# A change to a kernel

A Trainium2 kernel in raw Bass. Each change is traced through the code before it is run; then its result is given, and at the end why.

## The inputs

From the reference program:

~~~python
D_MODEL = 1024
BATCH = 1
SEQ = 2048
DEPTH = 1
N_MIXERS = 3
D_FF = 4 * D_MODEL
RMS_EPS = 1e-6
NEG_INF = -1e30
NUM_BUCKETS = 32
REL_MAX_DISTANCE = 2048
DA_HEAD_DIM = 64
DA_HEADS = D_MODEL // (2 * DA_HEAD_DIM)
DA_Q_BLOCK = 128
LRU_WIDTH = D_MODEL
LRU_BLOCK_WIDTH = 256
LRU_BLOCKS = LRU_WIDTH // LRU_BLOCK_WIDTH
CONV_WIDTH = 4
LRU_C = 8.0
DIL_HEAD_DIM = 64
DIL_HEADS = D_MODEL // DIL_HEAD_DIM
DIL_PATTERNS = ((128, 1), (512, 4), (2048, 16))
DIL_GROUPS = len(DIL_PATTERNS)
BAND_BLOCK = 128
N_BIAS_COLS = 2 * DA_HEADS
kernel_name = 'hybrid_diffattn_rglru_dilated_adaln'
_drawn_inputs = setup_inputs
def setup_inputs(seed: int = 0) -> dict:
    key = jax.random.key(seed)
    ks = iter(jax.random.split(key, 40))
    n_a = len(range(0, DEPTH, N_MIXERS))
    n_b = len(range(1, DEPTH, N_MIXERS))
    n_c = len(range(2, DEPTH, N_MIXERS))
    D, W = D_MODEL, LRU_WIDTH
    def nrm(shape, scale):
        return jax.random.normal(next(ks), shape, jnp.float32) * scale
    def gain(shape):
        return 1.0 + nrm(shape, 0.05)
    inp = {}
    inp['x'] = nrm((BATCH, SEQ, D), 1.0)
    inp['c'] = nrm((BATCH, D), 1.0)
    inp['rel_bias'] = nrm((NUM_BUCKETS, N_BIAS_COLS), 0.5)
    inp['w_ada'] = nrm((DEPTH, D, 6 * D), 0.5 * D ** -0.5)
    inp['b_ada'] = nrm((DEPTH, 6 * D), 0.02)
    inp['norm_mix'] = gain((DEPTH, D))
    inp['norm_mlp'] = gain((DEPTH, D))
    inp['mlp_w1'] = nrm((DEPTH, D, D_FF), D ** -0.5)
    inp['mlp_w2'] = nrm((DEPTH, D_FF, D), D_FF ** -0.5)
    inp['da_w_qkv'] = nrm((n_a, D, 3 * D), D ** -0.5)
    inp['da_w_o'] = nrm((n_a, D, D), D ** -0.5)
    inp['da_q_gain'] = gain((n_a, DA_HEAD_DIM))
    inp['da_k_gain'] = gain((n_a, DA_HEAD_DIM))
    inp['da_lam_q1'] = nrm((n_a, DA_HEAD_DIM), 0.1)
    inp['da_lam_k1'] = nrm((n_a, DA_HEAD_DIM), 0.1)
    inp['da_lam_q2'] = nrm((n_a, DA_HEAD_DIM), 0.1)
    inp['da_lam_k2'] = nrm((n_a, DA_HEAD_DIM), 0.1)
    inp['da_sub_gain'] = gain((n_a, 2 * DA_HEAD_DIM))
    inp['lru_w_in'] = nrm((n_b, D, 2 * W), D ** -0.5)
    inp['lru_conv_w'] = nrm((n_b, CONV_WIDTH, W), CONV_WIDTH ** -0.5)
    inp['lru_conv_b'] = nrm((n_b, W), 0.02)
    inp['lru_w_x'] = nrm((n_b, LRU_BLOCKS, LRU_BLOCK_WIDTH, LRU_BLOCK_WIDTH), LRU_BLOCK_WIDTH ** -0.5)
    inp['lru_b_x'] = nrm((n_b, W), 0.02)
    inp['lru_w_a'] = nrm((n_b, LRU_BLOCKS, LRU_BLOCK_WIDTH, LRU_BLOCK_WIDTH), LRU_BLOCK_WIDTH ** -0.5)
    inp['lru_b_a'] = nrm((n_b, W), 0.02)
    a_c = jax.random.uniform(next(ks), (n_b, W), jnp.float32, minval=0.9, maxval=0.999)
    a0 = a_c ** (1.0 / LRU_C)
    inp['lru_a_param'] = jnp.log(a0) - jnp.log1p(-a0)
    inp['lru_w_out'] = nrm((n_b, W, D), W ** -0.5)
    inp['dil_w_qkv'] = nrm((n_c, D, DIL_GROUPS * 3 * D), D ** -0.5)
    inp['dil_w_o'] = nrm((n_c, D, D), D ** -0.5)
    inp['dil_q_gain'] = gain((n_c, DIL_HEAD_DIM))
    inp['dil_k_gain'] = gain((n_c, DIL_HEAD_DIM))
    return inp
def setup_inputs(seed=0):
    import zlib
    import numpy as np
    out = dict(_drawn_inputs(seed))
    spreads = {}
    factors = {'norm_mix': 8.0,
     'da_q_gain': 8.0,
     'da_k_gain': 8.0,
     'da_lam_q1': 8.0,
     'da_lam_k1': 28.46,
     'da_lam_q2': 8.0,
     'da_lam_k2': 8.0,
     'da_sub_gain': 4.732,
     'norm_mlp': 3.26}
    for name, (base, spread) in spreads.items():
        noise = np.random.default_rng([zlib.crc32(name.encode()), seed]).standard_normal(out[name].shape)
        drawn = base * np.exp(spread * noise) if base else spread * noise
        out[name] = __import__('jax').numpy.asarray(drawn.astype(out[name].dtype))
    for name, factor in factors.items():
        out[name] = (out[name] * factor).astype(out[name].dtype)
    return out
~~~

## The kernel

This version passes the check below. Parts that the changes do not touch are left out, as marked.

~~~python
import math
from contextlib import ExitStack
import concourse.bass as bass
import numpy as np
from concourse import mybir
F32 = mybir.dt.float32
F32R = mybir.dt.float32r
ALU = mybir.AluOpType
ACT = mybir.ActivationFunctionType
AX_X = mybir.AxisListType.X
P = 128
D = 1024
S = 2048
F = 4 * D
DB = D // P
TB = S // P
HD = 64
HEADS = D // (2 * HD)
BANK = 512
SUPER = S // BANK
# ... lines 21 to 37 left out
class Scratch:
    def __init__(self, nc):
        def dram(name, shape):
            return nc.dram_tensor(name, shape, F32, kind="Internal").ap()
        self.bias_row = dram("bias_row", (2 * HEADS, DIAG))
        self.qk_hi = dram("qk_hi", (2 * HEADS, P, S))
        self.qk_lo = dram("qk_lo", (2 * HEADS, P, S))
        self.v_hi = dram("v_hi", (HEADS, P, TB, P))
        self.v_lo = dram("v_lo", (HEADS, P, TB, P))
        self.o_t = dram("o_t", (HEADS, P, S))
        self.l_sum = dram("l_sum", (P, TB, HEADS))
# ... lines 49 to 57 left out
        def sb(name, shape, dt=F32):
# ... lines 59 to 91 left out
def modulate(nc, ins, keep, scr, over):
    ADA_N = 256
    CHUNKS = 2 * D // ADA_N
    CJ = ADA_N // P
    ht_hi, ht_lo = over.ht_hi, over.ht_lo
    with ExitStack() as ctx:
        def sb(name, shape, dt=F32):
# ... lines 99 to 112 left out
        rel = sb("rel", [BUCKETS + 1, 2 * HEADS])
        hot = sb("hot", [BUCKETS + 1, DIAG])
        row = sb("row", [2 * HEADS, DIAG])
        ps_mod = pb("ps_mod", [P, 2 * DB])
        ps_row = pb("ps_row", [2 * HEADS, BANK])
# ... lines 118 to 147 left out
        with nc.Block() as block:
# ... lines 149 to 185 left out
            def _(act):
# ... lines 187 to 209 left out
                for g in range(SUPER):
                    for d in range(DB):
                        if d == DB // 2 and g + 1 < SUPER:
# ... lines 213 to 223 left out
                    if g + 2 < SUPER:
                        load_x(g + 2)
            @block.vector
            def _(dve):
# ... lines 228 to 270 left out
                for g in range(SUPER):
                    for d in range(DB):
                        if d == DB // 2 and g + 1 < SUPER:
# ... lines 274 to 283 left out
            def _(pe):
# ... lines 285 to 290 left out
                def transposes(g):
                    pe.wait_ge(x_n, 4 * g + 4)
                    for d in range(DB):
                        n = DB * g + d
                        if n >= 4:
                            pe.wait_ge(h_f, n - 3)
                        for t in range(4):
                            mm = nc.tensor.transpose(ps_t[n % 4][:, t * P:(t + 1) * P], x_of[g % 2][:, t, d * P:(d + 1) * P],
                                                     keep.ident[:])
                        mm.then_inc(x_t, 1)
# ... lines 301 to 312 left out
                for g in range(SUPER):
                    transposes(g)
def project(nc, ins, keep, scr, over):
    ht_hi, ht_lo, w_raw, w_in = over.ht_hi, over.ht_lo, over.w_raw, over.w_in
    ADA0 = 2 * DB
    with ExitStack() as ctx:
        def sb(name, shape, dt=F32):
# ... lines 320 to 363 left out
        with nc.Block() as block:
            def split_hi(act, c, first=False):
                for b in range(DB):
                    act.wait_ge(w_in[b], c * 16 + 16)
                    if not first and b < DB - 1:
                        act.wait_ge(w_free, (c - 1) * (DB - 1) + b + 1)
                    elif not first:
                        act.wait_ge(mm_ok, c * TB)
                    nc.scalar.copy(w_hi[:, b], w_raw[:, b]).then_inc(w_hi_ok, 1)
            def split_lo(dve, c):
                for b in range(DB):
                    dve.wait_ge(w_hi_ok, c * DB + b + 1)
                    nc.vector.tensor_tensor(w_lo[:, b], w_raw[:, b], f32(w_hi[:, b]),
                                            ALU.subtract).then_inc(w_lo_ok, 1)
# ... lines 378 to 433 left out
            def _(act):
                split_hi(act, 0, first=True)
# ... lines 436 to 458 left out
            def _(dve):
                split_lo(dve, 0)
                with dve.Fori(0, QK) as c:
                    for t in range(TB):
                        n = c * TB + t
                        if t == TB - 1:
                            split_lo(dve, c + 1)
                        dve.wait_ge(sq_ok, n + 1)
                        nc.vector.tensor_reduce(st[:, t % 2, 0], sq[:, t % 2].rearrange("p (g d) -> p g d", d=HD), AX_X,
                                                ALU.add).then_inc(ss_ok, 1)
                        dve.wait_ge(sd_ok, n + 1)
                        nc.vector.reciprocal(st[:, t % 2, 1], st[:, t % 2, 1]).then_inc(ri_ok, 1)
                        dve.wait_ge(ri_ok, n + 1)
                        dve.wait_ge(t_ok, n + 1)
                        nc.vector.tensor_tensor(qn[:, t % 2].rearrange("p (g d) -> p g d", d=HD),
                                                ps[t % 4][:].rearrange("p (g d) -> p g d", d=HD),
                                                st[:, t % 2, 1].rearrange("p (g b) -> p g b", b=1).to_broadcast([P, 8, HD]),
                                                ALU.mult).then_inc(ps_free, 1)
                for v in range(V):
                    for t in range(TB):
                        if v < V - 1 and t == TB - 1:
                            split_lo(dve, QK + v + 1)
                        j = v * TB + t
                        dve.wait_ge(ada_in[j % 2], 16 * (j // 2 + 1))
                        if j >= 2:
                            dve.wait_ge(ada_part, j - 1)
                        weighted_rows(nc, dve, keep, acc[:, j % 2], ada[:, j % 2], acc_ok, j)
                        dve.wait_ge(v_hi_ok, v * TB + t + 1)
                        nc.vector.tensor_tensor(p_lo[:, t % 2], ps[t % 4][:], f32(p_hi[:, t % 2]),
                                                ALU.subtract).then_inc(ps_free, 1)
                dve.wait_ge(ada_part, V * TB)
                nc.vector.tensor_tensor(keep.mod[:, ADA0:6 * DB], ps_mod[:], keep.b_ada[:, ADA0:6 * DB], ALU.add
                                        ).then_inc(mod_ok, 1)
                dve.wait_ge(mod_ok, 1)
                nc.vector.scalar_tensor_tensor(out=keep.affine[:, 1, :], in0=keep.mod[:, 4 * DB:5 * DB], scalar=1.0,
                                               in1=keep.norm_gain[:, 1, :], op0=ALU.add, op1=ALU.mult)
            @block.tensor
            def _(pe):
                def product(c, t):
                    n = c * TB + t
                    pe.wait_ge(ps_free, n + 1)
                    tok = slice(t * P, (t + 1) * P)
                    for b in range(DB):
                        if t == 0:
                            pe.wait_ge(w_lo_ok, c * DB + b + 1)
                        nc.tensor.matmul(ps[t % 4][:], ht_hi[:, b, tok], w_hi[:, b], start=(b == 0), stop=False)
                        nc.tensor.matmul(ps[t % 4][:], ht_hi[:, b, tok], w_lo[:, b], start=False, stop=False)
                        mm = nc.tensor.matmul(ps[t % 4][:], ht_lo[:, b, tok], w_hi[:, b], start=False, stop=(b == DB - 1))
                        if t == TB - 1 and b < DB - 1:
                            mm.then_inc(w_free, 1)
                    mm.then_inc(mm_ok, 1)
                def transposes(c, t, order):
                    n = c * TB + t
                    pe.wait_ge(ps_free, n + 5)
                    pe.wait_ge(qt_ok, n + 1)
                    for k in range(4):
                        mm = nc.tensor.transpose(pst[t % 2][:, k * P:(k + 1) * P], qn[:, t % 2, k * P:(k + 1) * P],
                                                 order[:])
                    mm.then_inc(t_ok, 1)
                product(0, 0)
                for first, order in ((0, keep.mirror), (QK // 2, keep.ident)):
                    with pe.Fori(first, first + QK // 2) as c:
                        for t in range(1, TB):
                            product(c, t)
                            transposes(c, t - 1, order)
                        product(c + 1, 0)
                        transposes(c, TB - 1, order)
                for n in range(V * TB):
                    if n:
                        product(QK + n // TB, n % TB)
                    pe.wait_ge(acc_ok, (n + 1) * DB)
                    nc.tensor.matmul(ps_mod[:, n:n + 1], acc[:, n % 2], keep.one[:], start=True, stop=True).then_inc(ada_part, 1)
def attend(nc, keep, scr):
    UNIT = 2 * BANK
    STEPS = TB
    SLOTS = 5
    WAYS = 2
    def keys(i):
        return (i + 1) * P
    def units(i):
        return -(-keys(i) // UNIT)
    def groups(i):
        return -(-keys(i) // BANK)
    def units_before(i):
        return sum(2 * units(k) for k in range(i))
    def groups_before(i):
        return sum(groups(k) for k in range(i))
    def pv_before(s):
        return sum(k + 1 for k in range(s))
# ... lines 548 to 556 stand in the diff
        c = i % 4
        slot = (pv_before(i // 4) + g) % SLOTS
        return t[:, slot, 0:w // P, c * P:(c + 1) * P]
    with ExitStack() as ctx:
        def sb(name, shape, dt=F32):
            return ctx.enter_context(nc.sbuf_tensor(name, shape, dt))
        def pb(name, shape):
            return ctx.enter_context(nc.psum_tensor(name, shape, F32))
        def sem(name):
            return ctx.enter_context(nc.semaphore(name))
        q_st = sb("q_st", [P, 2, S], F32R)
        k_hi = sb("k_hi", [P, 2, S], F32R)
        k_lo = sb("k_lo", [P, 2, S], F32R)
        v_hi = sb("v_hi_sb", [P, TB, P], F32R)
        v_lo = sb("v_lo_sb", [P, TB, P], F32R)
        bias = sb("bias", [P, 2, S])
        sc = sb("sc", [P, 2, 2, S])
        p_hi = sb("pt_hi", [P, SLOTS, 4, BANK], F32R)
        p_lo = sb("pt_lo", [P, SLOTS, 4, BANK], F32R)
        tf = sb("tf", [P, 2, BANK])
        o_sb = sb("o_sb", [P, 2, BANK])
        low = sb("low", [P, 2, 2, 2])
        den = sb("den", [P, 2, TB])
        coef = sb("coef", [P, 2])
        dens = sb("dens", [P, TB, HEADS])
        ps_s = pb("ps_s", [P, 2, UNIT])
        ps_t = [pb(f"ps_u{i}", [P, BANK]) for i in range(3)]
        ps_o = pb("ps_o", [P, BANK])
        q_in = [sem(f"q_in{c}") for c in range(SUPER)]
        k_in = [sem(f"k_in{c}") for c in range(SUPER)]
        v_in = [sem(f"v_in{c}") for c in range(SUPER)]
        b_in = [sem(f"b_in{c}") for c in range(SUPER)]
        s_ok = sem("s_ok")
        a_ok = sem("a_ok")
        e_ok = sem("e_ok")
        rec_ok = sem("rec_ok")
        coef_ok = sem("coef_ok")
        c_ok = sem("c_ok")
        t_ok = sem("tt_ok")
        even_hi = sem("even_hi")
        even_lo = sem("even_lo")
        odd_hi = sem("odd_hi")
        odd_lo = sem("odd_lo")
        pv_ok = sem("pv_ok")
        o_ok = sem("o_ok")
        o_out = [sem(f"o_out{i}") for i in range(2)]
# ... lines 603 to 620 stand in the diff
            return None if last else (h + 1, 0)
        with nc.Block() as block:
            @block.sync
            def _(sp):
                halves = (slice(0, HD), slice(HD, P))
                def part(src, i, c):
                    return src[bass.ds(i, 1)].rearrange("i (m d) s -> d (i m) s", m=2)[:, :, c * BANK:(c + 1) * BANK]
                def load_q(h, c):
                    cols = slice(c * BANK, (c + 1) * BANK)
                    for half, src in zip(halves, (scr.qk_hi, scr.qk_lo)):
                        sp.dma_start(f32(q_st[half, :, cols]), part(src, h, c)).then_inc(q_in[c], 16)
                def load_k(h, c):
                    cols = slice(c * BANK, (c + 1) * BANK)
                    for to, src in ((k_hi, scr.qk_hi), (k_lo, scr.qk_lo)):
                        for half in halves:
                            sp.dma_start(f32(to[half, :, cols]), part(src, h + HEADS, c)).then_inc(k_in[c], 16)
                def load_v(h, c):
                    at = slice(4 * c, 4 * c + 4)
                    for to, src in ((v_hi, scr.v_hi), (v_lo, scr.v_lo)):
                        sp.dma_start(f32(to[:, at]), src[bass.ds(h, 1)].rearrange("i p t e -> p (i t) e")[:, at]).then_inc(
                            v_in[c], 16)
                def load_bias(h, x):
                    rows = bass.AP(scr.bias_row.tensor, x * BANK, [[1, P], [DIAG, 2 * HEADS], [1, BANK]])
                    sp.dma_start(bias[:, :, x * BANK:(x + 1) * BANK], rows[:, bass.ds(h * 2, 2)]).then_inc(b_in[x], 16)
                def store_o(h, s):
                    cols = slice(s * BANK, (s + 1) * BANK)
                    sp.wait_ge(o_ok, h * SUPER + s + 2)
                    settle(sp, keep.passed)
                    sp.dma_start(scr.o_t[bass.ds(h, 1)].rearrange("i p s -> p (i s)")[:, cols], o_sb[:, s % 2]).then_inc(
                        o_out[s % 2], 16)
                def head(h, last):
                    for s in range(2):
                        store_o(h, s)
                        if not last:
                            sp.wait_ge(s_ok, h * UNITS + units_before(4 * s + 4))
                            settle(sp, keep.passed)
                            load_q(h + 1, s)
                    if not last:
                        sp.wait_ge(s_ok, h * UNITS + UNITS)
                        settle(sp, keep.passed)
                        load_k(h + 1, 0)
                        sp.wait_ge(a_ok, h * UNITS + UNITS + 2)
                        settle(sp, keep.passed)
                        load_bias(h + 1, SUPER - 1)
                        for c in range(1, SUPER):
                            load_k(h + 1, c)
                            load_bias(h + 1, SUPER - 1 - c)
                            if c >= 2:
                                load_q(h + 1, c)
                    store_o(h, 2)
                    if not last:
                        for g in range(SUPER):
                            sp.wait_ge(pv_ok, h * PV_GROUPS + pv_before(SUPER - 1) + g + 1 + SLOTS)
                            settle(sp, keep.passed)
                            load_v(h + 1, g)
                    store_o(h, 3)
                sp.sem_inc(a_ok, 2)
                sp.sem_inc(t_ok, 1)
                sp.sem_inc(even_lo, 2)
                sp.sem_inc(odd_hi, 1)
                sp.sem_inc(odd_lo, 2)
                sp.sem_inc(pv_ok, SLOTS)
                sp.sem_inc(o_ok, 1)
                for i in range(2):
                    sp.sem_inc(o_out[i], 16)
                for c in range(SUPER):
                    load_q(0, c)
                    load_k(0, c)
                    load_bias(0, SUPER - 1 - c)
                    load_v(0, c)
                with sp.Fori(0, HEADS - 1) as h:
                    head(h, False)
                head(HEADS - 1, True)
                sp.wait_ge(d_ok, 2 * HEADS)
                sp.dma_start(scr.l_sum, dens[:]).then_inc(d_out, 16)
                sp.wait_ge(d_out, 16)
                for i in range(2):
                    sp.wait_ge(o_out[i], 16 * (1 + HEADS * SUPER // 2))
# ... lines 699 to 712 stand in the diff
                            mm = nc.tensor.matmul(out, q_st[:, m, q_cols], k[:, m, b * BANK:b * BANK + w],
                                                  start=(k is k_hi), stop=(k is k_lo))
                    mm.then_inc(s_ok, 1)
                def transposes(h, i, g):
                    n = groups_before(i) + g
                    before = units_before(i) // 2
                    pe.wait_ge(c_ok, h * (UNITS // 2) + before + g // 2 + 1)
                    pe.wait_ge(odd_hi if n % 2 else even_lo, h * EACH + n // 2 + 1)
                    w = min(BANK, keys(i) - g * BANK)
                    for k in range(w // P):
                        at = g * BANK + k * P
                        mm = nc.tensor.transpose(ps_t[bank_of(n)][:, k * P:(k + 1) * P], sc[:, i % 2, 0, at:at + P],
                                                 keep.ident[:])
                    mm.then_inc(t_ok, 1)
                def pv(h, s, g):
                    slot = (pv_before(s) + g) % SLOTS
                    n = groups_before(4 * s + 3) + g + 1
                    pe.wait_ge(even_lo, h * EACH + (n + 1) // 2 + 2)
                    pe.wait_ge(odd_lo, h * EACH + n // 2 + 2)
                    pe.wait_ge(v_in[g], (h + 1) * 32)
                    if g == 0:
                        pe.wait_ge(o_ok, h * SUPER + s + 1)
                    for kb in range(4 * g, 4 * g + 4):
                        c0 = max(kb - 4 * s, 0) * P
                        for v, p in ((v_hi, p_lo), (v_lo, p_hi), (v_hi, p_hi)):
                            mm = nc.tensor.matmul(ps_o[:, c0:BANK], v[:, kb], p[:, slot, kb % 4, c0:BANK],
                                                  start=(kb == 0 and p is p_lo),
# ... lines 740 to 771 stand in the diff
                def out_of_psum(h, i, g):
                    n = groups_before(i) + g
                    w = min(BANK, keys(i) - g * BANK)
                    act.wait_ge(t_ok, h * GROUPS + n + 2)
                    if n % 2:
                        act.wait_ge(odd_lo, h * EACH + n // 2 + 1)
                        nc.scalar.copy(tf[:, (n // 2) % 2, 0:w], ps_t[2][:, 0:w])
                    if i % 4 == 0:
                        act.wait_ge(pv_ok, h * PV_GROUPS + pv_before(i // 4) + g + 1)
                    nc.scalar.copy(slot_view(p_hi, i, g, w), ps_t[bank_of(n)][:, 0:w].rearrange("p (k c) -> p k c", c=P)
                                   ).then_inc(odd_hi if n % 2 else even_hi, 1)
                def out_super(h, s):
                    act.wait_ge(pv_ok, h * PV_GROUPS + pv_before(s + 1) + SLOTS)
# ... lines 785 to 806 stand in the diff
                            continue
                        w = min(BANK, keys(i) - g * BANK)
                        pool.wait_ge(odd_hi, h * EACH + n // 2 + 2)
# ... lines 810 to 829 stand in the diff
                                                   bias[:, m, x0:x0 + w], 1.0,
                                                   low[:, i % 2, m, 0:1] if u else FAR, ALU.add, ALU.min,
                                                   low[:, i % 2, m, u:u + 1]).then_inc(a_ok, 1)
                def weigh(h, i):
                    n = h * STEPS + i
                    dve.wait_ge(e_ok, n * 2 + 2)
                    nc.vector.reciprocal(coef[:, 0:1], den[:, 1, i:i + 1]).then_inc(rec_ok, 1)
                    dve.wait_ge(rec_ok, n + 1)
                    nc.vector.scalar_tensor_tensor(out=coef[:, 1:2], in0=den[:, 0, i:i + 1], scalar=keep.neg_lambda[:],
                                                   in1=coef[:, 0:1], op0=ALU.mult, op1=ALU.mult).then_inc(coef_ok, 1)
                    dve.wait_ge(coef_ok, n + 1)
                def combine(h, i, u):
                    if u == 0:
                        weigh(h, i)
                    at = slice(u * UNIT, min((u + 1) * UNIT, keys(i)))
                    a, b = sc[:, i % 2, 0, at], sc[:, i % 2, 1, at]
                    nc.vector.scalar_tensor_tensor(out=a, in0=b, scalar=coef[:, 1:2], in1=a, op0=ALU.mult,
                                                   op1=ALU.add).then_inc(c_ok, 1)
                def split_lo(h, i, g):
                    n = groups_before(i) + g
                    dve.wait_ge(even_hi, h * EACH + n // 2 + 1)
# ... lines 851 to 881 stand in the diff
    def __init__(self, nc, ctx, ins):
        self.w_raw = ctx.enter_context(nc.sbuf_tensor("wf_raw", [P, 2, DB * self.FC], F32))
        self.h_hi = ctx.enter_context(nc.sbuf_tensor("h_hi_f0", [P, DB, BANK], F32R))
        self.h_lo = ctx.enter_context(nc.sbuf_tensor("h_lo_f0", [P, DB, BANK], F32R))
        self.w_in = [ctx.enter_context(nc.semaphore(f"wf_in{i}")) for i in range(2)]
        self.h_in = [ctx.enter_context(nc.semaphore(f"h_in{g}")) for g in range(2)]
        self.raw = [self.w_raw[:, 0].rearrange("p (b f) -> p b f", b=DB),
                    self.w_raw[:, 1].rearrange("p (b n) -> p b n", b=self.FB)]
        self.w1_v = ins["mlp_w1"][0].rearrange("(b p) f -> p b f", p=P)
        self.w2_v = ins["mlp_w2"][0].rearrange("(b p) n -> p b n", p=P)
    def load_w1(self, sp, f):
        sp.dma_start(self.raw[0], self.w1_v[:, :, bass.ds(f * self.FC, self.FC)]).then_inc(self.w_in[0], 16)
    def load_w2(self, sp, f):
        sp.dma_start(self.raw[1], self.w2_v[:, bass.ds(f * self.FB, self.FB)]).then_inc(self.w_in[1], 16)
def load_h2(sp, scr, ahead, g, h_hi, h_lo, at):
    for to, src in ((h_hi, scr.h2_hi), (h_lo, scr.h2_lo)):
        sp.dma_start(f32(to[:]), src[:, :, at:at + BANK]).then_inc(ahead.h_in[g], 16)
def mix(nc, ins, keep, scr, ahead):
    with ExitStack() as ctx:
        def sb(name, shape, dt=F32):
            return ctx.enter_context(nc.sbuf_tensor(name, shape, dt))
        def pb(name, shape):
            return ctx.enter_context(nc.psum_tensor(name, shape, F32))
        def sem(name):
            return ctx.enter_context(nc.semaphore(name))
        wo_raw = ahead.w_raw[:, 0].rearrange("p (i n) -> p i n", i=2)
        wo_hi = sb("wo_hi", [P, HEADS, D], F32R)
        wo_lo = sb("wo_lo", [P, HEADS, D], F32R)
        gate = sb("gate_m", [P, D])
        diag = sb("diag_m", [P, P])
        ones = sb("ones_m", [P, P])
        ot = sb("ot", [P, 2, HEADS, P])
        xr = sb("xr", [P, 2, D])
        den = sb("den_m", [P, TB, HEADS])
        sq = sb("sq_m", [P, D])
        st = sb("st_m", [P, 2, HEADS])
        on = sb("on", [P, D])
        o_hi = sb("o_hi", [P, 2, D], F32R)
        o_lo = sb("o_lo", [P, 2, D], F32R)
        x1 = sb("x1_m", [P, 2, D])
        sq2 = sb("sq2_m", [P, D])
        st2 = sb("st2_m", [P, 2])
        xn = sb("xn_m", [P, D])
        hf = sb("hf", [P, 2, D])
        h_hi = sb("h_hi_m", [P, 2, D], F32R)
        h_lo = sb("h_lo_m", [P, 2, D], F32R)
        ps_a = pb("ps_a", [P, D])
        ps_b = pb("ps_b", [P, D])
        ps_y = pb("ps_y", [P, D])
        ps_d = pb("ps_d", [P, D])
        wo_in = [sem(f"wo_in{i}") for i in range(2)]
        wo_hi_ok = sem("wo_hi_ok")
        wo_lo_ok = sem("wo_lo_ok")
        gate_d = sem("gate_d")
        gate_m = sem("gate_mm")
        gate_ok = sem("gate_ok")
        den_in = sem("den_in")
        den_ok = sem("den_ok")
        o_in = [sem(f"o_in{i}") for i in range(2)]
        x_in = [sem(f"xm_in{i}") for i in range(2)]
        ta_ok = sem("ta_ok")
        sq_ok = sem("sqm_ok")
        ss_ok = sem("ssm_ok")
        var_ok = sem("var_ok")
        sd_ok = sem("sdm_ok")
        ri_ok = sem("rim_ok")
        on_ok = sem("on_ok")
        tb_ok = sem("tb_ok")
        ohi_ok = sem("ohi_ok")
        olo_ok = sem("olo_ok")
        y_ok = sem("y_ok")
        gy_ok = sem("gy_ok")
        x1_ok = sem("x1_ok")
        sq2_ok = sem("sq2_ok")
        sd2_ok = sem("sd2_ok")
        ri2_ok = sem("ri2_ok")
        xn_ok = sem("xn_ok")
        td_ok = sem("td_ok")
        hf_ok = sem("hf_ok")
        hhi_ok = sem("hhi_ok")
# ... lines 962 to 967 left out
        wide = lambda a: a.rearrange("p (b n) -> p b n", n=1).to_broadcast([P, HEADS, P])
        class Block:
# ... lines 970 to 974 left out
            def reaches(self, n):
                return not isinstance(self.t, int) or self.t >= n
            def valid(self):
                return not isinstance(self.t, int) or 0 <= self.t < TB
# ... lines 979 to 990 left out
        with nc.Block() as block:
            @block.sync
            def _(sp):
# ... lines 994 to 1012 left out
                def body(at):
                    if isinstance(at(0).t, int) and at(0).t == TB - 4:
# ... lines 1015 to 1028 left out
                for hh in range(HEADS):
# ... lines 1030 to 1035 left out
                sp.wait_ge(wo_lo_ok, HEADS)
# ... lines 1037 to 1052 left out
            def _(act):
# ... lines 1054 to 1096 left out
                for hh in range(HEADS):
# ... lines 1098 to 1101 left out
            def _(dve):
                def gate_row(first, j):
                    if j:
                        dve.wait_ge(gate_m, j)
                    nc.vector.tensor_scalar(diag[:], keep.ident[:], keep.mod[:, first + j:first + j + 1], None,
# ... lines 1107 to 1164 left out
                for hh in range(HEADS):
# ... lines 1166 to 1171 left out
            def _(pe):
                def transposes_a(b):
# ... lines 1174 to 1176 left out
                    for hh in range(HEADS):
                        mm = nc.tensor.transpose(ps_a[:, hh * P:(hh + 1) * P], ot[:, b.side, hh], keep.ident[:])
                    mm.then_inc(ta_ok, 1)
                def transposes_b(b):
# ... lines 1181 to 1183 left out
                    for hh in range(HEADS):
                        mm = nc.tensor.transpose(ps_b[:, hh * P:(hh + 1) * P], on[:, hh * P:(hh + 1) * P], keep.mirror[:])
                    mm.then_inc(tb_ok, 1)
                def product(b, n):
# ... lines 1188 to 1190 left out
                    else:
                        pe.wait_ge(gate_ok, 1)
                        pe.wait_ge(wo_lo_ok, HEADS)
                    at = slice(n * BANK, (n + 1) * BANK)
                    for hh in range(HEADS):
# ... lines 1196 to 1198 left out
                        mm = nc.tensor.matmul(ps_y[:, at], o_lo[:, b.side, hs], wo_hi[:, hh, at], start=False,
                                              stop=(hh == HEADS - 1))
# ... lines 1201 to 1223 left out
def mlp(nc, keep, scr, ahead, out):
# ... lines 1225 to 1227 left out
    CHUNKS = F // FC
    TG = HT // BANK
# ... lines 1230 to 1232 left out
    with ExitStack() as ctx:
        def sb(name, shape, dt=F32):
# ... lines 1235 to 1285 left out
        with nc.Block() as block:
            @block.sync
            def _(sp):
# ... lines 1289 to 1302 left out
                def store_acc(half, g):
                    for t in range(g * UB, (g + 1) * UB):
                        unit = ((half + 1) * CHUNKS - 1) * TG + g
                        sp.wait_ge(add_ok, unit * YB + (t % UB + 1) * NB + 4)
# ... lines 1307 to 1317 left out
                for half in range(HALVES):
                    with sp.Fori(2, CHUNKS) as f:
                        load_w(half * CHUNKS + f, f)
                    if half < HALVES - 1:
                        then = (half + 1) * CHUNKS
                        load_h(half + 1, 0)
                        load_w(then, 0)
                        load_h(half + 1, 1)
                        load_w(then + 1, 1)
# ... lines 1327 to 1334 left out
            def _(pool):
# ... lines 1336 to 1348 left out
                def body(half, then, i, parity, last):
                    if not last:
                        w2_gate(i + 1)
                    unit_lo(i, 1)
                    if not last:
# ... lines 1354 to 1357 left out
            def _(act):
# ... lines 1359 to 1366 left out
                def unit(i, g):
# ... lines 1368 to 1375 left out
                def head():
                    split(0, 0, more=1)
                    unit(0, 0)
                def body(half, then, i, parity, last):
                    if not last:
                        split(i + 1, 1 - parity)
                    unit(i, 1)
                    if not last:
                        unit(i + 1, 0)
                rounds(act, head, body)
            @block.vector
            def _(dve):
# ... lines 1388 to 1398 left out
                def adds(half, i, g):
# ... lines 1400 to 1410 left out
                def body(half, then, i, parity, last):
                    if not last:
                        split(i + 1, 1 - parity)
                    squares(i, 1)
                    adds(half, i, 0)
                    if not last:
                        squares(i + 1, 0)
                    adds(half, i, 1)
# ... lines 1419 to 1429 left out
            def _(pe):
# ... lines 1431 to 1461 left out
                def body(half, then, i, parity, last):
                    hidden(half, i, 1, parity)
                    products(i, 0, parity)
                    if not last:
                        hidden(then, i + 1, 0, 1 - parity)
# ... lines 1467 to 1503 left out
~~~

## The check

Each version is built for the chip and then run in the instruction-level simulator with its race detector on. The run must end, and the outputs must be finite and agree with the reference within bounds. A version can fail by a data race, a semaphore race, a deadlock, NaN or inf, wrong values, a read of memory that it has not written, or a refusal by the build. The simulator fills memory that was never written with NaN and refuses most reads of bytes that still belong to an earlier tile.

## Change 1, to the kernel above

~~~diff
--- before.py
+++ after.py
@@ -548,9 +548,10 @@
     UNITS, GROUPS, PV_GROUPS = units_before(STEPS), groups_before(STEPS), pv_before(SUPER)
     EACH = GROUPS // WAYS
     assert GROUPS % (2 * WAYS) == 0 and PV_GROUPS % SLOTS == 0 and UNITS % 2 == 0
-    PV_AT = {(0, 0): [(3, 0)], (1, 0): [(3, 1)], (2, 0): [(3, 2)], (3, 0): [(3, 3)], (5, 0): [(0, 0)], (8, 0): [(1, 0)],
-             (9, 0): [(1, 1)], (12, 0): [(2, 0)], (12, 3): [(2, 1)], (13, 0): [(2, 2)]}
-    OUT_AT = {3: [(3, 3)], 6: [(0, 0)], 10: [(1, 1)], 14: [(2, 2)]}
+    PV_AT = {(1, 0): [(3, 0)], (2, 0): [(3, 1)], (3, 0): [(3, 2)], (4, 0): [(3, 3)], (6, 0): [(0, 0)], (10, 0): [(1, 0)],
+             (11, 0): [(1, 1)], (13, 0): [(2, 0)], (13, 3): [(2, 1)], (14, 3): [(2, 2)]}
+    OUT_AT = {4: [(3, 3)], 6: [(0, 0)], 11: [(1, 1)], 15: [(2, 2)]}
+    TURN = 6
     def bank_of(n):
         return 2 if n % 2 else n // 2 % 2
     def slot_view(t, i, g, w):
@@ -603,18 +604,26 @@
         d_ok = sem("d_ok")
         d_out = sem("d_out")
         def steps_of(eng, step):
-            for i in range(SUPER):
+            for i in range(TURN):
                 step(0, i, False)
             with eng.Fori(0, HEADS - 1) as h:
-                for i in range(SUPER, STEPS):
+                for i in range(TURN, STEPS):
                     step(h, i, False)
-                for i in range(SUPER):
+                for i in range(TURN):
                     step(h + 1, i, False)
-            for i in range(SUPER, STEPS):
+            for i in range(TURN, STEPS):
                 step(HEADS - 1, i, True)
+        def at_start(h):
+            return isinstance(h, int) and h == 0
+        def preceding(h, i):
+            if i:
+                return h, i - 1
+            return None if at_start(h) else (h - 1, STEPS - 1)
+        def place(i, m, u):
+            return units_before(i) + (1 - m) * units(i) + u
         def carried(h, table, i):
             return [(h - (s == SUPER - 1), s, g) for s, g in table.get(i, [])
-                    if not (s == SUPER - 1 and isinstance(h, int) and h == 0)]
+                    if not (s == SUPER - 1 and at_start(h))]
         def following(h, i, last):
             if i < STEPS - 1:
                 return h, i + 1
@@ -699,14 +708,14 @@
             @block.tensor
             def _(pe):
                 def scores(h, i, m, u):
-                    n = units_before(i) + m * units(i) + u
+                    n = place(i, m, u)
                     pe.wait_ge(a_ok, h * UNITS + n + 1)
                     q_cols = slice(i * P, (i + 1) * P)
-                    if i % 4 == 0 and m == 0 and u == 0:
+                    if i % 4 == 0 and m == 1 and u == 0:
                         pe.wait_ge(q_in[i // 4], (h + 1) * 32)
                     for b in range(2 * u, min(2 * u + 2, groups(i))):
                         w = min(BANK, keys(i) - b * BANK)
-                        if i == 4 * b and m == 0:
+                        if i == 4 * b and m == 1:
                             pe.wait_ge(k_in[b], (h + 1) * 64)
                         out = ps_s[:, n % 2, (b % 2) * BANK:(b % 2) * BANK + w]
                         for k in (k_hi, k_lo):
@@ -740,32 +749,36 @@
                                                   stop=(kb == 4 * s + 3 and v is v_hi and p is p_hi))
                     mm.then_inc(pv_ok, 1)
                 def step(h, i, last):
-                    then = following(h, i, last)
+                    then, past = following(h, i, last), preceding(h, i)
+                    rest = [(*then, 0, u) for u in range(units(then[1]))] if then else []
+                    for g in range(groups(past[1]) + 1 if past else 0):
+                        for at in carried(h, PV_AT, (i, g)):
+                            pv(*at)
+                        if g < groups(past[1]):
+                            transposes(*past, g)
+                            if g % 2 and rest:
+                                scores(*rest.pop(0))
+                    for unit in rest:
+                        scores(*unit)
+                    then = then and following(*then, last)
                     if then:
                         for u in range(units(then[1])):
                             scores(*then, 1, u)
-                    for g in range(groups(i) + 1):
-                        for at in carried(h, PV_AT, (i, g)):
-                            pv(*at)
-                        if g < groups(i):
-                            transposes(h, i, g)
-                    then = then and following(*then, last)
-                    if then:
-                        for u in range(units(then[1])):
-                            scores(*then, 0, u)
-                for m in range(2):
+                for m in (1, 0):
                     for u in range(units(0)):
                         scores(0, 0, m, u)
                 for u in range(units(1)):
-                    scores(0, 1, 0, u)
+                    scores(0, 1, 1, u)
                 steps_of(pe, step)
+                for g in range(groups(STEPS - 1)):
+                    transposes(HEADS - 1, STEPS - 1, g)
                 for g in range(SUPER):
                     pv(HEADS - 1, SUPER - 1, g)
             @block.scalar
             def _(act):
                 def exponentials(h, i, m):
-                    u = units_before(i) + (m + 1) * units(i)
-                    act.wait_ge(a_ok, h * UNITS + u + 2)
+                    n = place(i, m, units(i) - 1)
+                    act.wait_ge(a_ok, h * UNITS + n + 3)
                     s = sc[:, i % 2, m, 0:keys(i)]
                     nc.scalar.activation(s, s, ACT.Exp, bias=low[:, i % 2, m, units(i) - 1:units(i)], scale=-1.0,
                                          accum_out=den[:, m, i:i + 1]).then_inc(e_ok, 1)
@@ -785,22 +798,23 @@
                     act.wait_ge(o_out[s % 2], 16 * (h * (SUPER // 2) + s // 2 + 1))
                     nc.scalar.copy(o_sb[:, s % 2], ps_o[:]).then_inc(o_ok, 1)
                 def step(h, i, last):
-                    then = following(h, i, last)
-                    if then:
-                        exponentials(*then, 0)
-                    for g in range(groups(i)):
-                        out_of_psum(h, i, g)
+                    then, past = following(h, i, last), preceding(h, i)
+                    for g in range(groups(past[1]) if past else 0):
+                        out_of_psum(*past, g)
                     if then:
                         exponentials(*then, 1)
+                        exponentials(*then, 0)
                     for h_out, s, _ in carried(h, OUT_AT, i):
                         out_super(h_out, s)
-                for m in range(2):
-                    exponentials(0, 0, m)
+                exponentials(0, 0, 1)
+                exponentials(0, 0, 0)
                 steps_of(act, step)
+                for g in range(groups(STEPS - 1)):
+                    out_of_psum(HEADS - 1, STEPS - 1, g)
                 out_super(HEADS - 1, SUPER - 1)
             @block.gpsimd
             def _(pool):
-                def step(h, i, last):
+                def split_lo(h, i):
                     for g in range(groups(i)):
                         n = groups_before(i) + g
                         if n % 2 == 0:
@@ -810,20 +824,27 @@
                         nc.gpsimd.tensor_tensor(slot_view(p_lo, i, g, w),
                                                 tf[:, (n // 2) % 2, 0:w].rearrange("p (k c) -> p k c", c=P),
                                                 f32(slot_view(p_hi, i, g, w)), ALU.subtract).then_inc(odd_lo, 1)
+                def step(h, i, last):
+                    if preceding(h, i):
+                        split_lo(*preceding(h, i))
                 steps_of(pool, step)
+                split_lo(HEADS - 1, STEPS - 1)
             @block.vector
             def _(dve):
-                def add_bias(h, i, m, u, first=False):
-                    n = units_before(i) + m * units(i) + u
+                def add_bias(h, i, m, u):
+                    n = place(i, m, u)
                     dve.wait_ge(s_ok, h * UNITS + n + 1)
                     w = min(UNIT, keys(i) - u * UNIT)
                     x0 = (STEPS - 1 - i) * P + u * UNIT
-                    if i % 4 == 0 and m == 0 and u == 0:
+                    if i % 4 == 0 and m == 1 and u == 0:
                         dve.wait_ge(b_in[SUPER - 1 - i // 4], (h + 1) * 16)
                     if u:
                         dve.wait_ge(a_ok, h * UNITS + n + 2)
-                    read = groups_before(i - 1) if i >= 2 else -groups(STEPS - 1) if i == 0 else 0
-                    if not first:
+                    if m == 1 and not (at_start(h) and i < 2):
+                        dve.wait_ge(c_ok, h * (UNITS // 2) + units_before(i) // 2 - units((i - 1) % STEPS))
+                    if m == 0 and not (at_start(h) and i < 2):
+                        before = sum(groups((i - k) % STEPS) for k in (1, 2))
+                        read = groups_before(i) - before + min(2 * u + 2, groups(i), groups((i - 2) % STEPS))
                         dve.wait_ge(t_ok, h * GROUPS + read + 1)
                     settle(dve, keep.passed)
                     nc.vector.tensor_tensor_reduce(sc[:, i % 2, m, u * UNIT:u * UNIT + w], ps_s[:, n % 2, 0:w],
@@ -851,31 +872,34 @@
                     w = min(BANK, keys(i) - g * BANK)
                     nc.vector.tensor_tensor(slot_view(p_lo, i, g, w), ps_t[bank_of(n)][:, 0:w].rearrange("p (k c) -> p k c", c=P),
                                             f32(slot_view(p_hi, i, g, w)), ALU.subtract).then_inc(even_lo, 1)
+                def even_groups(i):
+                    return [g for g in range(groups(i)) if (groups_before(i) + g) % 2 == 0]
                 def keep_sums(h, i0, i1):
                     nc.vector.tensor_copy(dens[:, i0:i1, bass.ds(h, 1)],
                                           den[:, 0, i0:i1].rearrange("p (t b) -> p t b", b=1)).then_inc(d_ok, 1)
                 def step(h, i, last):
-                    then = following(h, i, last)
+                    then, past = following(h, i, last), preceding(h, i)
                     if i == STEPS - 1:
                         keep_sums(h, 0, TB - 1)
                     if then:
                         for u in range(units(then[1])):
-                            add_bias(*then, 0, u)
+                            add_bias(*then, 1, u)
+                    adds = [(*then, 0, u) for u in range(units(then[1]))] if then else []
+                    evens = even_groups(past[1]) if past else []
+                    while adds or evens:
+                        if evens:
+                            split_lo(*past, evens.pop(0))
+                        if adds:
+                            add_bias(*adds.pop(0))
                     for u in range(units(i)):
                         combine(h, i, u)
-                    adds = [(*then, 1, u) for u in range(units(then[1]))] if then else []
-                    evens = [g for g in range(groups(i)) if (groups_before(i) + g) % 2 == 0]
-                    while adds or evens:
-                        if adds:
-                            add_bias(*adds.pop(0))
-                        if evens:
-                            split_lo(h, i, evens.pop(0))
                     if i == STEPS - 1:
                         keep_sums(h, TB - 1, TB)
-                for m in range(2):
-                    for u in range(units(0)):
-                        add_bias(0, 0, m, u, first=True)
+                for m in (1, 0):
+                    add_bias(0, 0, m, 0)
                 steps_of(dve, step)
+                for g in even_groups(STEPS - 1):
+                    split_lo(HEADS - 1, STEPS - 1, g)
 class Ahead:
     FC = 256
     FB = FC // P
~~~

### Trace

1. Hunks in order.
 - Tables: `PV_AT` and `OUT_AT` move to later steps, and `TURN = 6` is new.
 - `steps_of` splits the heads at 6 instead of 4. `at_start`, `preceding` and `place` are new, and `place` puts m=1 before m=0.
 - PE: the `scores` index changes, and the `q_in`/`k_in` waits move to m=1. `step` transposes the preceding step's `sc` and interleaves scores. The prologue is reordered and tail transposes are added.
 - ACT: `exponentials` takes its index from `place`. `out_of_psum` moves to the preceding step, with a tail.
 - Pool: `split_lo` is delayed by one step, with a tail.
 - DVE: `add_bias` gets a new `c_ok` wait and a new `t_ok` formula. The adds and splits now precede `combine`, with a tail.
 No tile, shape or dtype changes, so no space sum is needed.

2. Constants. `units` is 1 for i≤7 and 2 after, so UNITS=48. `groups` is 1,2,3,4 per four steps. `groups_before` is 0,1,2,3,4,6,8,10,12,15,18,21,24,28,32,36, then 40. EACH=20. `pv_before` is 0,1,3,6,10. Start values are a_ok 2, t_ok 1, even_lo 2, odd_hi 1, odd_lo 2, pv_ok 5 and o_ok 1.

3. Does every engine follow `place`? The PE prologue gives (0,m1), (0,m0), (1,m1), which are n=0,1,2. Step 0 gives (1,m0)=3 and (2,m1)=4. DVE adds (0,m1), (0,m0), then (1,m1), (1,m0). At i=8, n=16,17 are m1 and 18,19 are m0; PE step 7 pops m0 u0 then u1, in the same order. `pe.wait_ge(a_ok, h * UNITS + n + 1)` means that add n-2 is complete, which frees `ps_s[:, n % 2]`. ACT waits for n+3, so add n is complete. The sums agree, and 48 is even, so parity holds across heads.

4. Are inputs awaited at first use? m=1 is now first, and `q_in`, `k_in` (`i == 4 * b and m == 1`) and `b_in` all moved with it. At i=4, x0=1408, which lies in chunk 2 = `SUPER - 1 - i // 4`. In the loop PE asks for k of head h+1 in step (h,14), after issuing the last scores of head h. SP's `wait_ge(s_ok, h * UNITS + UNITS)` can then be met. Before it SP needs only `store_o(h,1)`, fed by `out_super` at ACT step 11. The bias load waits for all 48 adds, which DVE finishes in step 14, and its reader is in step 15. No cycle there.

5. Could `add_bias` overwrite `sc` too early, now that transposes trail by a step?
 - For m=1 the last reader is `combine` of i-2. The wait is `units_before(i) // 2 - units((i - 1) % STEPS)`: i=2 gives 2-1=1, i=9 gives 10-2=8 (combines of 0..7), and i=0 gives 24h-2, which is everything through step 14.
 - For m=0 the last reader is the transposes of i-2. i=2,u=0 gives 2-2+1=1, wait 2, transpose 0 complete. i=10,u=0 gives 18-6+2=14 (groups 12,13 of step 8); u=1 gives 15. i=8,u=1 gives min(4,3,2)=2, all of step 6. i=0 gives -8+1=-7, group 0 of step 14, and only 128 columns are written. i=1 gives -3, group 0 of step 15.
 The exempt case `at_start(h) and i < 2` has no predecessor. `low` and the in-place exponential are covered too, since those combines waited on `e_ok`.

6. Can DVE, PE and ACT block each other inside a step? Take step 13 (past 12, n=24..27, then 14). DVE adds (14,m1) first; these scores were issued in PE step 12, and combine 12 is complete. PE transposes g0 and g1, then issues scores (14,m0,0), needing only add (14,m1,0). DVE splits g0, then adds (14,m0,0), needing t_ok for g0,g1, both issued earlier. PE's g2, even index 13, asks even_lo ≥14, so 12 splits complete; the g0 split (index 12) is not needed. DVE then splits g2 and adds u=1 after g3 and the second score. For past 9 (n=15,16,17) the only even group is g1, issued before the first score. ACT takes all four copies before its exponentials, so it never waits on an add before feeding the splits. Everything points backward.

7. `combine(h,i)` now stands after these adds. It waits for the exponentials of i, issued in ACT step i-1 from adds in DVE step i-1. PE's `transposes(*past, g)` wait for combines of i-1, in DVE step i-1. At step 0 of head 0 `preceding` gives None, and every engine guards it.

8. Do the pv times still meet their operands and slots?
 - (0,0) at step 6 needs groups through 3, transposed in step 4. (1,0) at 10 needs n≤10, transposed in step 8. (2,0) at 13 needs n≤21, transposed in step 12. (3,0) at next step 1 needs n=36, transposed in next step 0.
 - Slot reuse: step 5 copies i=4 and needs (3,0),(3,1), issued at steps 1,2. Step 9 needs up to (0,0), issued at 6. Step 13 copies i=12: g=2 needs (2,0) at (13,0), and g=3 needs (2,1) at (13,3), ahead of transpose g3.
 - `ps_o`: (0,0) waits for the output at ACT step 4, (1,0) for step 6, (2,0) for step 11, and (3,0) for step 15. Each is earlier.
 Keys (13,3) and (14,3) exist because steps 12 and 13 have four groups. The pv order stays cyclic, so the slot ordinals hold.

9. PSUM conflicts: ACT's copy of an even bank precedes DVE's split by `even_hi`, and PE rewrites that bank only after the split two evens earlier (`even_lo`). The odd bank waits for `odd_hi`, posted by the second ACT copy. `tf` waits for `odd_lo`. Pool touches SBUF only. ACT's pv wait covers `p_hi`, and through even_hi/odd_hi also the `p_lo` writers.

10. Tails and loads. With last=True, step 14 gives `then`=(7,15), then None; step 15 issues no scores. PE transposes all four groups of step 15, and ACT, Pool and DVE have matching tails before pv(7,3,g). i=15 is not a multiple of 4, so those copies wait for no pv. `load_v(h+1,g)` waits for pv(h,3,g), at next steps 1 to 4, before pv(h+1,0,0) at 6. In `keep_sums`, the first 15 columns are copied before the adds of (h+1,0) that release the exponential overwriting `den`.

11. Body of `settle` is not printed; it still stands after all the waits in `add_bias`, the new one included. It is not judged further.

12. Weighing: no stale read, no missing order and no cycle was found. The riskiest new access is `add_bias` for m=0 writing `sc[:, i % 2, 0]` while PE is part way through transposing it; `dve.wait_ge(t_ok, h * GROUPS + read + 1)` with the per-unit `read` closes it. The forecast is a pass, with residual doubt on schedule cycles around pv and loads.

Verdict before the run: it passes the check (chance of passing: 88 in 100).

### Result

The version passed the check.

## Why change 1 passed

A near version failed with a data race:

~~~text
RaceCondition: Single-core race (core 0)
WRITE(sc) without proper synchronization with prior op READ(sc) which is DVE instruction #694, but this WRITE is only synchronized with DVE instructions through #693.
Prior Instruction I-7135 : DVE TensorScalarPtr wait:S[coef_ok]>=1 out=[dt.float32@sc_set:[[8192, 128], [1, 128]]] in=[dt.float32@sc_set+2048:[[8192, 128], [1, 128]], dt.float32@coef_set+1:[[2, 128], [1, 1]], dt.float32@sc_set:[[8192, 128], [1, 128]]] op0=AluOpType.mult reverse0=False op1=AluOpType.add reverse1=False apply_transpose=False is_tensor_scalar_addr=False is_scalar_tensor_tensor=True is_tensor_tensor_scan=False negate_second_output=False  update:S[c_ok]++1
[cut]
~~~

From that version to this one:

~~~diff
--- before.py
+++ after.py
@@ -841,4 +841,6 @@
                     if u:
                         dve.wait_ge(a_ok, h * UNITS + n + 2)
+                    if m == 1 and not (at_start(h) and i < 2):
+                        dve.wait_ge(c_ok, h * (UNITS // 2) + units_before(i) // 2 - units((i - 1) % STEPS))
                     if m == 0 and not (at_start(h) and i < 2):
                         before = sum(groups((i - k) % STEPS) for k in (1, 2))
~~~

The weakest place is `add_bias` for m=1. `place` puts m=1 first, so it writes `sc[:, i % 2, 1]` before any m=0 wait for that step. `combine` of i-2, also on the vector engine, reads that half.

In the earlier kernel every `add_bias` not marked `first` waited on `t_ok`, m=1 included. For i=2 that was `t_ok` 2, meaning transpose 0 was complete, and that transpose had waited for `c_ok`. Now `t_ok` is awaited only for m=0.

The line that holds is `dve.wait_ge(c_ok, h * (UNITS // 2) + units_before(i) // 2 - units((i - 1) % STEPS))`. For i=2 it gives 2-1=1, so combine 0 is complete.

The near version lacks only this wait. Its message names as reader the `combine` I-7135, which reads `sc_set+2048`, 128 wide: slot 0, m=1, step 0. The writer is cut; likely it is `add_bias(0, 2, 1, 0)`, ordered only through #693 when #694 was needed.

The deciding rule is the message's: program order on one engine does not order this write after that read. The Trainium skill states the like for a read after a write on VectorE; it measures no write after read.

On a chip. No chip run of this version is shown, and a pass in the simulator leaves that open.

The trace in hindsight. The forecast was right. Step 5 decided it: it closes m=1 with the `c_ok` line, and 1, 8 and 24h-2 recount correctly, as do its `t_ok` values 1, 14, 15, -7 and -3 and its minimum of 2 for i=8, u=1. The near run concerns this m=1 line, whereas step 12 named the m=0 write as riskiest.

Step 4 is false in "Before it SP needs only `store_o(h,1)`": `head` also runs `store_o(h, 0)` and waits on `s_ok` for `units_before(4)` and `units_before(8)` first. The conclusion of no cycle stands.

Step 1 overstates the move of `OUT_AT`: its entry `6: [(0, 0)]` keeps its step. Step 11 rests on the unprinted `settle`. The pass settles step 12's doubt about cycles around pv and loads, in the simulator.

To carry over. When a reordering makes a different write the first to reuse a buffer, check that this write itself waits for the buffer's last reader, even a reader on the same VectorE queue, because the wait that covered it may now stand only on a later write.
